# A change to a kernel

A Trainium2 kernel in raw Bass. Each change is traced through the code before it is run; then its result is given, and at the end why.

## The inputs

From the reference program:

~~~python
D_MODEL = 1024
BATCH = 1
SEQ = 512
DEPTH = 1
D_A = D_MODEL
CONV_A_WIDTH = 3
D_R = (D_MODEL * 5) // 4
N_RG_BLOCKS = 10
RG_BLOCK = D_R // N_RG_BLOCKS
CONV_R_WIDTH = 4
RG_C = 8.0
SPLITS = (D_A, 2 * D_A, 3 * D_A, 3 * D_A + D_R, 3 * D_A + 2 * D_R, 3 * D_A + 2 * D_R + D_MODEL)
D_IN = 3 * D_A + 2 * D_R + 2 * D_MODEL
N_EXPERTS = 16
N_GROUPS = 4
EXPERTS_PER_GROUP = N_EXPERTS // N_GROUPS
TOP_K = 2
D_FF_EXPERT = D_MODEL // 2
DN_ALPHA = (2.0 * DEPTH) ** 0.25
DN_BETA = (8.0 * DEPTH) ** -0.25
LN_EPS = 1e-5
kernel_name = 'hybrid_conv_rglru_grouped_moe_deepnorm'
_drawn_inputs = setup_inputs
def setup_inputs(seed: int = 0) -> dict:
    key = jax.random.key(seed)
    ks = jax.random.split(key, 24)
    def nrm(k, shape, scale):
        return jax.random.normal(k, shape, jnp.float32) * scale
    u = jax.random.uniform(ks[10], (DEPTH, D_R), jnp.float32, minval=0.9, maxval=0.999)
    p = u ** (1.0 / RG_C)
    rg_lambda = jnp.log(p) - jnp.log1p(-p)
    return {
        'x': nrm(ks[0], (BATCH, SEQ, D_MODEL), 1.0),
        'w_in': nrm(ks[1], (DEPTH, D_MODEL, D_IN), D_MODEL ** -0.5),
        'conv_a_w': nrm(ks[2], (DEPTH, CONV_A_WIDTH, D_A), CONV_A_WIDTH ** -0.5),
        'w_branch_a': nrm(ks[3], (DEPTH, D_A, D_MODEL), DN_BETA * D_A ** -0.5),
        'conv_r_w': nrm(ks[4], (DEPTH, CONV_R_WIDTH, D_R), CONV_R_WIDTH ** -0.5),
        'conv_r_b': nrm(ks[5], (DEPTH, D_R), 0.01),
        'w_rg_a': nrm(ks[6], (DEPTH, N_RG_BLOCKS, RG_BLOCK, RG_BLOCK), RG_BLOCK ** -0.5),
        'b_rg_a': nrm(ks[7], (DEPTH, N_RG_BLOCKS, RG_BLOCK), 0.01),
        'w_rg_x': nrm(ks[8], (DEPTH, N_RG_BLOCKS, RG_BLOCK, RG_BLOCK), RG_BLOCK ** -0.5),
        'b_rg_x': nrm(ks[9], (DEPTH, N_RG_BLOCKS, RG_BLOCK), 0.01),
        'rg_lambda': rg_lambda,
        'w_branch_r': nrm(ks[11], (DEPTH, D_R, D_MODEL), DN_BETA * D_R ** -0.5),
        'w_out': nrm(ks[12], (DEPTH, D_MODEL, D_MODEL), DN_BETA * D_MODEL ** -0.5),
        'ln1_g': 1.0 + nrm(ks[13], (DEPTH, D_MODEL), 0.02),
        'ln1_b': nrm(ks[14], (DEPTH, D_MODEL), 0.02),
        'w_router': nrm(ks[15], (D_MODEL, N_EXPERTS), D_MODEL ** -0.5),
        'b_router': nrm(ks[16], (N_EXPERTS,), 0.01),
        'w_exp_gate': nrm(ks[17], (DEPTH, N_EXPERTS, D_MODEL, D_FF_EXPERT), D_MODEL ** -0.5),
        'w_exp_up': nrm(ks[18], (DEPTH, N_EXPERTS, D_MODEL, D_FF_EXPERT), D_MODEL ** -0.5),
        'w_exp_down': nrm(ks[19], (DEPTH, N_EXPERTS, D_FF_EXPERT, D_MODEL), DN_BETA * D_FF_EXPERT ** -0.5),
        'ln2_g': 1.0 + nrm(ks[20], (DEPTH, D_MODEL), 0.02),
        'ln2_b': nrm(ks[21], (DEPTH, D_MODEL), 0.02),
    }
def setup_inputs(seed=0):
    import zlib
    import numpy as np
    out = dict(_drawn_inputs(seed))
    spreads = {}
    factors = {'b_rg_a': 84.043, 'b_rg_x': 32.393, 'ln2_g': 25.722, 'ln2_b': 23.947, 'conv_r_b': 2.717}
    for name, (base, spread) in spreads.items():
        noise = np.random.default_rng([zlib.crc32(name.encode()), seed]).standard_normal(out[name].shape)
        drawn = base * np.exp(spread * noise) if base else spread * noise
        out[name] = __import__('jax').numpy.asarray(drawn.astype(out[name].dtype))
    for name, factor in factors.items():
        out[name] = (out[name] * factor).astype(out[name].dtype)
    return out
~~~

## The kernel

This version passes the check below. Parts that the changes do not touch are left out, as marked.

~~~python
from contextlib import ExitStack
import concourse.bass as bass
from concourse import mybir
P = 128
F32 = mybir.dt.float32
F32R = mybir.dt.float32r
BF16 = mybir.dt.bfloat16
I32 = mybir.dt.int32
U32 = mybir.dt.uint32
ACT = mybir.ActivationFunctionType
ALU = mybir.AluOpType
AX = mybir.AxisListType.X
ds = bass.ds
KIB = 1024
LN_EPS = 1e-5
GELU_A = 0.044715
GELU_S = 2.0 * 0.7978845608028654
class Chain:
    def __init__(self, eng, sem):
        self.eng, self.sem, self.n = eng, sem, 0
    def link(self, ins):
        ins.then_inc(self.sem, 1)
        self.n = self.n + 1
        self.eng.wait_ge(self.sem, self.n)
# ... lines 25 to 30 left out
def trunk_moe(nc, x, w_in, conv_a_w, w_branch_a, conv_r_w, conv_r_b, w_rg_a, b_rg_a, w_rg_x, b_rg_x,
              rg_lambda, w_branch_r, w_out, ln1_g, ln1_b, w_router, b_router,
              w_exp_gate, w_exp_up, w_exp_down, ln2_g, ln2_b, out):
    _, S, D = x.shape
    DR = conv_r_b.shape[1]
    NE, DF = w_exp_gate.shape[1], w_exp_gate.shape[3]
    GRP = 4
    NG = NE // GRP
# ... lines 39 to 47 stand in the diff
    COL_GA, COL_GR = 3 * D + 2 * DR, 4 * D + 2 * DR
    N_XR = 0
    N_A = N_XR + KR
# ... lines 51 to 58 left out
    SH = S // HALVES
    x2 = x.rearrange("a s d -> (a s) d")
    out2 = out.rearrange("a s d -> (a s) d")
    win_v = w_in[0].rearrange("(k p) n -> p k n", p=P)
# ... lines 63 to 70 stand in the diff
            return nc.alloc_sbuf_tensor_at(name, shape, dt, offset=base + int(kib * KIB))
        def sem(name):
            return ctx.enter_context(nc.semaphore(name))
        zbuf = at("zbuf", 0, [P, KR, S])
# ... lines 75 to 82 left out
        zero = at("zero", 92, [P, D])
# ... lines 84 to 102 left out
        x1 = at("x1", 186, [P, TT, D])
        ident = at("ident", 202, [P, P])
        before = at("before", 202.5, [P, P])
        ones = at("ones", 203, [P, P])
        chan = at("chan", 203.5, [P, P])
        wr = at("wr", 204, [P, KD, NE])
        decay = at("decay", 204.5, [P, 8, KR])
# ... lines 110 to 123 stand in the diff
        sel = at("sel", 161, [P, TT, NE], BF16)
        r6 = at("r6", 161.25, [P, TT, NG, 6])
        onehot = at("onehot", 155.25, [P, 2, TT, NE])
# ... lines 127 to 133 left out
        xe = at("xe", 138, [P, D])
        xe_hi = at("xe_hi", 142, [P, KD, P], F32R)
        xe_lo = at("xe_lo", 146, [P, KD, P], F32R)
        sg = at("sg", 150, [P, DF])
        hb = at("hb", 152, [P, DF])
        hT_hi = at("hT_hi", 154, [P, KF, P], F32R)
# ... lines 140 to 148 stand in the diff
        ps6 = [psC[0][:, 0, :], psC[0][:, 1, :], psC[1][:, 0, :], psC[1][:, 1, :], psB[0], psB[1]]
        back_ps = [pairs[2], pairs[2], pairs[0], pairs[1]]
        x_landed = [sem(f"x_landed{t}") for t in range(TT)]
# ... lines 152 to 154 left out
        masks = sem("masks")
        pool_step = sem("pool_step")
# ... lines 157 to 166 left out
        tile_done = sem("tile_done")
# ... lines 168 to 206 left out
        x1_done = sem("x1_done")
# ... lines 208 to 210 left out
        lmax_done = sem("lmax_done")
        exp_done = sem("exp_done")
        sel_done = sem("sel_done")
# ... lines 214 to 221 stand in the diff
        gu_lo = sem("gu_lo")
        gu_used = sem("gu_used")
        d_hi = sem("d_hi")
        d_lo = sem("d_lo")
        d_used = sem("d_used")
        xe_landed = sem("xe_landed")
        xe_t = sem("xe_t")
        xe_h = sem("xe_h")
        xe_l = sem("xe_l")
        silu_done = sem("silu_done")
        h_done = sem("h_done")
        h_t = sem("h_t")
        h_h = sem("h_h")
# ... lines 235 to 248 stand in the diff
        C_CR = lambda k, j: 3 * KD + k * KR + j
        C_CB = 3 * KD + 4 * KR
# ... lines 251 to 253 left out
        def load_expert(sp, b, s, expert=None, again=False):
            if again or b > 0:
                if s < 4:
                    sp.wait_ge(gu_lo, b * 4 + (s - 3))
                else:
                    sp.wait_ge(d_lo, b * 2 + (s - 5))
            if expert is not None:
                sp.wait_ge(gu_lo, 4 * NE)
            e = b if expert is None else expert
            w = (w_exp_gate, w_exp_up, w_exp_down)[s // 2]
            w = w[0, e] if isinstance(e, int) else w[0, ds(e, 1)].rearrange("a k n -> (a k) n")
            if s < 4:
                src = w.rearrange("(k p) n -> p k n", p=P)[:, 4 * (s % 2):4 * (s % 2) + 4, :]
            else:
                src = w.rearrange("(k p) n -> p k n", p=P)[:, :, (s - 4) * DF:(s - 3) * DF]
            sp.dma_start(est[s][:], src).then_inc(e_landed[s], 16)
        @block.sync
        def _(sp):
            for t in range(TT):
                sp.dma_start(x1[:, t, :], x2[t * P:(t + 1) * P, :]).then_inc(x_landed[t], 16)
# ... lines 274 to 322 left out
            for n in range(HALVES * KD):
# ... lines 324 to 331 left out
                if n == 4:
                    load_expert(sp, 0, 2)
                if n == 6:
                    for q, v in enumerate((ln1_g, ln1_b)):
# ... lines 336 to 344 stand in the diff
            with sp.Fori(3, NE) as b:
                for s in range(4):
                    load_expert(sp, b, s, again=True)
# ... lines 348 to 351 left out
            sp.wait_ge(plan_done, 2)
            more = sp.value_load(plan[0:1, 7:8], min_val=0, max_val=BLOCKS - NE)
            with sp.If(more > 0):
                with sp.Fori(0, more) as i:
                    e = sp.value_load(plan[0:1, ds(i, 1)], min_val=0, max_val=NE - 1)
                    for s in range(6):
# ... lines 358 to 366 stand in the diff
            nc.gpsimd.memset(ones[:], 1.0).then_inc(pool_step, 1)
            nc.gpsimd.memset(zero[:], 0.0).then_inc(pool_step, 1)
            nc.gpsimd.iota(iota_e[:], pattern=[[1, NE]], base=0, channel_multiplier=0,
                           allow_small_or_imprecise_dtypes=True).then_inc(pool_step, 1)
            nc.gpsimd.iota(slots[:], pattern=[[1, P]], base=0, channel_multiplier=0,
                           allow_small_or_imprecise_dtypes=True).then_inc(pool_step, 1)
            pool.wait_ge(pool_step, 4)
            nc.gpsimd.affine_select(out=ident[:], in_=ones[:], compare_op=ALU.is_equal, fill=0.0,
                                    base=0, pattern=[[-1, P]], channel_multiplier=1).then_inc(masks, 1)
            nc.gpsimd.affine_select(out=before[:], in_=ones[:], compare_op=ALU.is_gt, fill=0.0,
                                    base=0, pattern=[[1, P]], channel_multiplier=-1).then_inc(masks, 1)
# ... lines 378 to 446 stand in the diff
            for t in range(TT):
                pe.wait_ge(x_landed[t], 16)
                for k in range(KD):
                    mm = pe.transpose(pairs[t][:, k // 4, (k % 4) * P:(k % 4 + 1) * P],
                                      x1[:, t, k * P:(k + 1) * P], ident[:])
                mm.then_inc(xt_t, 1)
            pe.wait_ge(rows_landed, 16 * 6)
            pe.wait_ge(xt_lo, TT)
            pe.transpose(psB[0][:, 0:NROW], rows[0:NROW, :], ident[0:NROW, 0:NROW]).then_inc(chan_t, 1)
            def product(bank, stat, moving, K, ready=None):
                (s_hi, s_lo), (m_hi, m_lo) = stat, moving
                for k in range(K):
# ... lines 459 to 462 left out
                    mm = pe.matmul(bank, s_lo[:, k, :], m_hi[:, k, :], start=False, stop=(k == K - 1))
                return mm
            def tile(N, p, bank, moving, K=KD, ready=None):
                pe.wait_ge(w_lo, N + 1)
                product(bank, (whi[p], wlo[p]), moving, K, ready).then_inc(tile_done, 1)
# ... lines 468 to 539 left out
            def warm(n, bank=psB[1]):
                for _ in range(n):
                    pe.matmul(bank, ehi[0][:, 0, 0:P], ehi[0][:, 0, :], start=True, stop=True)
# ... lines 543 to 574 left out
            warm(3)
            x1_back(3)
            router(2)
            warm(2)
# ... lines 579 to 585 stand in the diff
                              start=(q == 0), stop=False)
                pe.matmul(psB[1][:, t * NE:(t + 1) * NE], before_b[:], sel[:, t, :], start=(t == 0), stop=True)
            for q in range(TT):
                mm = pe.matmul(psB[1][:, TT * NE:(TT + 1) * NE], ones_b[:], sel[:, q, :],
# ... lines 590 to 597 stand in the diff
                mm.then_inc(xe_t, 1)
            def gate_up(b, first=False):
                pe.wait_ge(xe_l, b + 1)
                for s in range(4):
# ... lines 602 to 604 left out
                    for k in range(4):
# ... lines 606 to 608 left out
                        mm = pe.matmul(psA[s // 2], xe_lo[:, q, :], ehi[s][:, k, :], start=False,
                                       stop=(q == KD - 1))
                    mm.then_inc(gu_used, 1)
            def hidden_t(b, first=False):
# ... lines 613 to 615 left out
                for k in range(KF):
                    mm = pe.transpose(psC[1][:, 0, k * P:(k + 1) * P], hb[:, k * P:(k + 1) * P], ident[:])
                mm.then_inc(h_t, 1)
            def down(b, first=False):
                pe.wait_ge(h_l, b + 1)
                for s in range(2):
                    if not first:
                        pe.wait_ge(y_evac, b * 2 + (s - 1))
                    pe.wait_ge(d_lo, b * 2 + (s + 1))
                    for k in range(KF):
                        pe.matmul(psB[s], hT_hi[:, k, :], ehi[4 + s][:, k, :], start=(k == 0), stop=False)
                        pe.matmul(psB[s], hT_hi[:, k, :], elo[4 + s][:, k, :], start=False, stop=False)
# ... lines 628 to 642 stand in the diff
            gate_up(1)
            rows_t(2)
# ... lines 645 to 655 left out
            pe.wait_ge(plan_done, 2)
            more = pe.value_load(plan[0:1, 7:8], min_val=0, max_val=BLOCKS - NE)
            with pe.If(more > 0):
                with pe.Fori(0, more) as i:
                    rows_t(i + NE)
# ... lines 661 to 680 stand in the diff
            def hi(N, p, K=KD, first=False):
                n, half = N
                act.wait_ge(w_landed[p], half * 16 + 16)
                if not first:
                    act.wait_ge(tile_done, n - 1)
                A(whi[p][:, 0:K, :], wst[p][:, 0:K, :], ACT.Copy).then_inc(w_hi, 1)
            for t in range(TT):
                act.wait_ge(xt_t, t + 1)
                A(xT_hi[:, :, t * P:(t + 1) * P], pairs[t][:].rearrange("p a (b c) -> p (a b) c", c=P),
                  ACT.Copy).then_inc(xt_hi, 1)
# ... lines 691 to 694 left out
            A(decay[:, 1, :], chan[:, C_LAM:C_LAM + KR], ACT.Abs).then_inc(decay_act, 1)
            act.wait_ge(decay_act, 1)
            A(decay[:, 2, :], decay[:, 1, :], ACT.Exp, scale=-1.0).then_inc(decay_act, 1)
            def conv_start(j, p, first=False):
                act.wait_ge(tile_done, j + 1)
                if not first:
                    act.wait_ge(ix_done, j - 1)
                A(xc[p][:], psA[p], ACT.Identity, bias=_col(chan, C_CB, j),
                  scale=_col(chan, C_CR(3, 0), j)).then_inc(xc_start, 1)
# ... lines 704 to 741 left out
            with act.Fori(0, KD // 2) as i:
                for q in range(2):
                    j, m = 2 * i + q, 3 * q
                    N = lambda n: (6 * i + (N_A + m + n), 3 * i + (N_A + m + n) // 2)
                    act.wait_ge(tile_done, 6 * i + (N_A + m + 1))
                    act.wait_ge(v_done, j)
                    A(tmp[0][:], ps6[m], ACT.Copy).then_inc(c_read, 1)
# ... lines 749 to 752 left out
                    A(tmp[2][:], tmp[1][:], ACT.Identity, bias=0.0, scale=_col(chan, C_CA(2, 0), j)).then_inc(t_start, 1)
                    if q == 0:
                        A(tf[:, ds(i * QC, QC)], zf[:, ds(i * QC, QC)], ACT.Tanh, scale=-0.5)
                        A(zf[:, ds(i * QC, QC)], zf[:, ds(i * QC, QC)], ACT.Exp).then_inc(a_done, 1)
# ... lines 757 to 763 stand in the diff
                    A(_tile(ya, 2 * i + p), psA[p], ACT.Copy).then_inc(ya_done, 1)
                    hi((2 * i + (N_BA + p + 2), i + (N_BA + p + 2) // 2), p)
                    if p == 0:
                        act.wait_ge(a_done, i + 1)
                        A(tf[:, ds(i * QC, QC)], tf[:, ds(i * QC, QC)], ACT.Sqrt).then_inc(sq_done, 1)
            act.wait_ge(bt_done, 4)
            with act.Fori(0, KR // 2) as i:
                for p in range(2):
                    j = 2 * i + p
                    act.wait_ge(tile_done, 2 * i + (N_YR + p + 1))
                    act.wait_ge(hg_done, 2 * i)
                    A(yr[p][:], psB[p], ACT.Copy).then_inc(y_sq, 1)
                    hi((2 * i + (N_YR + p + 2), i + (N_YR + p + 2) // 2), p)
                    act.wait_ge(y_q, j + 1)
                    A(tmp[2][:], tmp[1][:], ACT.Sigmoid, scale=GELU_S * GELU_A).then_inc(y_sig, 1)
            def hg_round(j):
                act.wait_ge(hg_done, j + 1)
                A(_tile(hg_hi, j), _tile(ibuf, j), ACT.Copy).then_inc(hg_h, 1)
            act.wait_ge(hg_done, KR)
            with act.Fori(0, KD // 2) as i:
                for p in range(2):
                    act.wait_ge(tile_done, 2 * i + (N_GA + p + 1))
                    act.wait_ge(m_done, 2 * i + p)
                    A(tmp[6][:], psA[p], ACT.Sigmoid).then_inc(ga_read, 1)
# ... lines 788 to 839 left out
            act.wait_ge(tile_done, N_END)
# ... lines 841 to 849 left out
            A(r16[1][:], r16[0][:], ACT.Exp).then_inc(exp_done, 1)
            def rows_round(b, first=False):
                act.wait_ge(xe_t, b + 1)
                if not first:
                    act.wait_ge(gu_used, b * 4)
                A(xe_hi[:], psC[0][:].rearrange("p a (k c) -> p (a k) c", c=P), ACT.Copy).then_inc(xe_h, 1)
            def silu(b, first=False):
# ... lines 857 to 859 left out
                A(sg[:], psA[0], ACT.Silu).then_inc(silu_done, 1)
            def hidden_round(b, first=False):
                act.wait_ge(h_t, b + 1)
                if not first:
                    act.wait_ge(d_used, b * 2)
# ... lines 865 to 878 stand in the diff
                e_round(b + 1, 1)
                silu(b, first)
# ... lines 881 to 883 left out
                for s in range(2):
                    if prev:
                        e_round(b, 4 + s)
                        y_out(b - 1, s, first_prev)
                hidden_round(b, first)
            turn(0, prev=False, first=True)
            turn(1, first_prev=True)
            with act.Fori(2, NE - 1) as b:
                turn(b)
            silu(NE - 1)
            e_round(NE - 1, 4)
            y_out(NE - 2, 0)
            hidden_round(NE - 1)
            e_round(NE - 1, 5)
            y_out(NE - 2, 1)
            for s in range(2):
                y_out(NE - 1, s)
            act.wait_ge(plan_done, 2)
            more = act.value_load(plan[0:1, 7:8], min_val=0, max_val=BLOCKS - NE)
            with act.If(more > 0):
                with act.Fori(0, more) as i:
# ... lines 905 to 907 left out
                    rows_round(b)
                    silu(b)
                    for s in range(2):
                        e_round(b, 4 + s)
# ... lines 912 to 920 stand in the diff
        def _(dve):
            V = nc.vector
# ... lines 923 to 935 left out
            V.tensor_copy(chan[:, 0:NROW], psB[0][:, 0:NROW]).then_inc(chan_ready, 1)
            lo(1, 1)
            dve.wait_ge(decay_act, 2)
            e, s1, s2, acc = (decay[:, n, :] for n in (2, 3, 4, 5))
# ... lines 940 to 1063 left out
            def br(i, last):
                for p in range(2):
# ... lines 1066 to 1070 left out
                    V.tensor_tensor(tmp[1][:], tmp[0][:], _tile(ya, j), ALU.add).then_inc(mf_done, 1)
# ... lines 1072 to 1084 left out
            def e_rest_part(s, part):
                dve.wait_ge(gu_hi, s + 1)
                h = slice(2 * part, 2 * part + 2)
                ins = V.tensor_tensor(elo[s][:, h, :], est[s][:, h, :], ehi[s][:, h, :], ALU.subtract)
                if part == 1:
                    ins.then_inc(gu_lo, 1)
            def residual(t):
                dve.wait_ge(y_t, t + 1)
                for h in range(2):
                    ins = V.scalar_tensor_tensor(x1[:, t, h * S:(h + 1) * S], x1[:, t, h * S:(h + 1) * S],
                                                 ALPHA, psC[t % 2][:, h, :], ALU.mult, ALU.add)
                ins.then_inc(res_done, 1)
# ... lines 1097 to 1110 stand in the diff
                dve.wait_ge(std_done, count)
                chain.link(V.reciprocal(stat[:, 32 + u:32 + u + n], stat[:, 30 + u:30 + u + n]))
                for v in range(u, u + n):
                    ins = V.scalar_tensor_tensor(stat[:, 34 + v:35 + v], stat[:, 32 + v:33 + v],
# ... lines 1115 to 1118 left out
            def scale_rows(row, src, u, gb, done):
                chain.link(V.scalar_tensor_tensor(row, src, stat[:, 24 + 2 * u:25 + 2 * u], gb[:, 0, :],
                                                  ALU.subtract, ALU.mult))
                V.scalar_tensor_tensor(row, row, stat[:, 38 + u:39 + u], gb[:, 1, :],
                                       ALU.mult, ALU.add).then_inc(done, 1)
# ... lines 1124 to 1149 left out
            dve.wait_ge(x1_done, TT)
# ... lines 1151 to 1153 left out
            def b16(v):
                return v[:].unsqueeze(2).to_broadcast([P, TT, NE])
            def tt(o, a, b, op):
# ... lines 1157 to 1163 stand in the diff
               brow[:].unsqueeze(1).to_broadcast([P, TT, NE]), ALU.add)
            red(r1[0][:], r16[0][:], ALU.max)
            V.tensor_tensor(r16[0][:], r16[0][:], b16(r1[0]), ALU.subtract).then_inc(lmax_done, 1)
# ... lines 1167 to 1193 left out
            oh1, oh2 = (onehot[:, n] for n in range(2))
            first_of(oh1, r1[6], pm[:], NE, r1[5], chosen[:, 0])
            chain.link(V.scalar_tensor_tensor(pm[:], oh1, -4.0, pm[:], ALU.mult, ALU.add))
            red(r1[7][:], pm[:], ALU.max)
            first_of(oh2, r1[8], pm[:], NE, r1[7], chosen[:, 0])
# ... lines 1199 to 1219 stand in the diff
            chain.link(V.tensor_tensor_scan(inc, ones[:, 0:NE], ext, 0.0, ALU.mult, ALU.add))
            tt(bb, inc, ext, ALU.subtract)
            tt(bb, bb, iota_e[:], ALU.subtract)
# ... lines 1223 to 1227 left out
            for n in range(2):
                ins = V.tensor_tensor(chosen[:, n], onehot[:, n], row[:], ALU.mult)
            chain.link(ins)
            red(rowsum[:], chosen[:], ALU.add)
            V.tensor_copy(dest[:], rowsum[:]).then_inc(dest_done, 1)
            more_n = BLOCKS - NE
            below, owner = chosen[:].rearrange("p a t e -> p (a t) e")[:, 0:more_n], rowsum[:].rearrange("p a t -> p (a t)")[:, 0:more_n]
            dve.wait_ge(dest_done, 1)
            tt(below, inc.unsqueeze(1).to_broadcast([P, more_n, NE]),
               iota_e[:, 0:more_n].unsqueeze(2).to_broadcast([P, more_n, NE]), ALU.is_le)
# ... lines 1238 to 1246 stand in the diff
                V.tensor_tensor(xe_lo[:], psC[0][:].rearrange("p a (k c) -> p (a k) c", c=P), xe_hi[:],
                                ALU.subtract).then_inc(xe_l, 1)
            def hidden(b, first=False):
# ... lines 1250 to 1253 left out
                V.tensor_tensor(hb[:], sg[:], psA[1], ALU.mult).then_inc(h_done, 1)
# ... lines 1255 to 1277 left out
            dve.wait_ge(plan_done, 2)
            more = dve.value_load(plan[0:1, 7:8], min_val=0, max_val=BLOCKS - NE)
            with dve.If(more > 0):
                with dve.Fori(0, more) as i:
# ... lines 1282 to 1284 left out
                    rows_rest(b)
                    hidden(b)
# ... lines 1287 to 1307 stand in the diff
    act.wait_ge(var_done, count + 1)
    act.activation(stat[:, 30 + u:30 + u + n], stat[:, 28 + u:28 + u + n], ACT.Sqrt).then_inc(std_done, 1)
# ... lines 1310 to 1336 left out
~~~

## The check

Each version is built for the chip and then run in the instruction-level simulator with its race detector on. The run must end, and the outputs must be finite and agree with the reference within bounds. A version can fail by a data race, a semaphore race, a deadlock, NaN or inf, wrong values, a read of memory that it has not written, or a refusal by the build. The simulator fills memory that was never written with NaN and refuses most reads of bytes that still belong to an earlier tile.

## Change 1, to the kernel above

~~~diff
--- before.py
+++ after.py
@@ -39,9 +39,8 @@
     KD, KR, KF = D // P, DR // P, DF // P
     TT = S // P
     ALPHA = 2.0 ** 0.25
-    HEAD = P * 5 // 8
     BLOCKS = NE + (2 * S - 1) // (P + 1)
-    ZEROS = 16 * 2 * BLOCKS
+    TRASH = S
     assert (S, D, DR, NE, DF) == (512, 1024, 1280, 16, 512)
     COL_H, COL_B, COL_C = 0, D, 2 * D
     COL_XR, COL_YR = 3 * D, 3 * D + DR
@@ -63,8 +62,9 @@
     wba_v = w_branch_a[0].rearrange("(k p) n -> p k n", p=P)
     wbr_v = w_branch_r[0].rearrange("(k p) n -> p k n", p=P)
     wout_v = w_out[0].rearrange("(k p) n -> p k n", p=P)
-    xs = nc.dram_tensor("xs", (BLOCKS * P, D), F32, kind="Internal").ap()
-    ys = nc.dram_tensor("ys", (BLOCKS * P, D), F32, kind="Internal").ap()
+    x1d = nc.dram_tensor("x1d", (S, D), F32, kind="Internal").ap()
+    acc = nc.dram_tensor("acc", (S + P, D), F32, kind="Internal").ap()
+    tab = nc.dram_tensor("tab", (BLOCKS * P, 2), I32, kind="Internal").ap()
     with ExitStack() as ctx:
         base = (nc.sbuf_base + 31) // 32 * 32
         def at(name, kib, shape, dt=F32):
@@ -110,14 +110,20 @@
         brow = at("brow", 204.875, [P, NE])
         iota_e = at("iota_e", 204.9375, [P, NE])
         stat = at("stat", 206, [P, 48])
-        gates = at("gates", 205.125, [P, 2, TT])
         dest = at("dest", 205.1875, [P, 2, TT], U32)
         ones_b = at("ones_b", 205.5, [P, P], BF16)
         before_b = at("before_b", 205.75, [P, P], BF16)
-        slots = at("slots", 206.25, [P, P])
-        alpha_i = at("alpha_i", 206.75, [P, P])
+        slots = at("slots", 206.25, [P, P], BF16)
+        pick = at("pick", 206.5, [P, 2, TT, 2], I32)
+        pick_w = at("pick_w", 206.5, [P, 2, TT, 2])
+        lists = at("lists", 206.625, [P, BLOCKS, 2], I32)
+        listed_w = at("listed_w", 206.625, [P, BLOCKS, 2])
+        vacant = at("vacant", 207, [P, BLOCKS, 2], I32)
         plan = at("plan", 205.25, [P, 8], I32)
-        full = at("full", 205.3125, [P, BLOCKS], I32)
+        pick0 = at("pick0", 205.28125, [P, 2], U32)
+        cur = at("cur", 205.3125, [P, 1], I32)
+        keys = at("keys", 205.34375, [P, 2, TT])
+        tokid = at("tokid", 205.375, [P, TT, 2], BF16)
         r16 = [at(f"r16_{i}", 154 + 0.25 * i, [P, TT, NE]) for i in range(20)]
         r4 = [at(f"r4_{i}", 159.5 + 0.0625 * i, [P, TT, NG]) for i in range(8)]
         r1 = [at(f"r1_{i}", 160 + 0.015625 * 2 * i, [P, TT]) for i in range(16)]
@@ -140,9 +146,8 @@
         hT_lo = at("hT_lo", 156, [P, KF, P], F32R)
         yb = at("yb", 158, [P, D])
         ln2_gb = at("ln2_gb", 162, [P, 2, D])
-        block0 = at("block0", 152, [P, TT, P])
-        diag = at("diag", 104, [P, 2, TT, P])
-        yg = at("yg", 0, [P, 2, TT, D])
+        chosen_by = at("chosen_by", 152, [P, 2, TT, P], BF16)
+        xa = at("xa", 0, [P, TT, D])
         pairs = [ctx.enter_context(nc.psum_tensor(f"ps{n}", [P, 2, S], F32)) for n in "CDAB"]
         psC = pairs[0:2]
         psA, psB = ([pair[:, i, :] for i in range(2)] for pair in pairs[2:4])
@@ -214,8 +219,17 @@
         pos_done = sem("pos_done")
         dest_done = sem("dest_done")
         plan_done = sem("plan_done")
-        zero_done = sem("zero_done")
+        trash_zeroed = sem("trash_zeroed")
+        tab_cleared = sem("tab_cleared")
+        x1_stored = sem("x1_stored")
+        acc_seeded = sem("acc_seeded")
+        key_done = sem("key_done")
+        by_done = sem("by_done")
+        pick_t = sem("pick_t")
+        pick_done = sem("pick_done")
         scat = sem("scat")
+        lists_landed = sem("lists_landed")
+        cur_done = sem("cur_done")
         dve_step = sem("dve_step")
         e_landed = [sem(f"e_landed{s}") for s in range(6)]
         gu_hi = sem("gu_hi")
@@ -235,14 +249,8 @@
         h_l = sem("h_l")
         y_evac = sem("y_evac")
         y_stored = sem("y_stored")
-        y_rest_stored = sem("y_rest_stored")
-        all_stored = sem("all_stored")
         ln2_landed = sem("ln2_landed")
         got = [sem(f"got{t}") for t in range(TT)]
-        diag_done = sem("diag_done")
-        picked0 = sem("picked0")
-        block0_done = sem("block0_done")
-        sum_done = sem("sum_done")
         out_ready = sem("out_ready")
         stored = sem("stored")
         C_CA = lambda k, j: k * KD + j
@@ -336,9 +344,16 @@
                         sp.dma_start(ln1_gb[:, q, :], v.to_broadcast([P, D])).then_inc(ln1_landed, 16)
                 if n in (7, 9, 11):
                     load_expert(sp, 0, (n - 1) // 2)
-            for s in range(6):
+            for s in range(2):
+                load_expert(sp, 1, s)
+            for t in range(TT):
+                sp.wait_ge(x1_done, t + 1)
+                sp.dma_start(x1d[t * P:(t + 1) * P, :], x1[:, t, :]).then_inc(x1_stored, 16)
+            for s in range(2, 6):
                 if s == 5:
-                    sp.wait_ge(xe_landed, 32)
+                    sp.wait_ge(xe_landed, 16)
+                    for t in range(TT):
+                        sp.dma_start(acc[t * P:(t + 1) * P, :], x1[:, t, :]).then_inc(acc_seeded, 16)
                 load_expert(sp, 1, s)
             for s in range(4):
                 load_expert(sp, 2, s)
@@ -358,9 +373,12 @@
                         load_expert(sp, i + NE, s, expert=e, again=True)
             for n, v in enumerate((ln2_g, ln2_b)):
                 sp.dma_start(ln2_gb[:, n, :], v.to_broadcast([P, D])).then_inc(ln2_landed, 16)
+            sp.wait_ge(y_stored, (more + NE) * 16)
+            for t in range(TT):
+                sp.dma_start(xa[:, t, :], acc[t * P:(t + 1) * P, :]).then_inc(got[t], 16)
             for t in range(TT):
                 sp.wait_ge(out_ready, t + 1)
-                sp.dma_start(out2[t * P:(t + 1) * P, :], yg[:, 0, t, :]).then_inc(stored, 16)
+                sp.dma_start(out2[t * P:(t + 1) * P, :], xa[:, t, :]).then_inc(stored, 16)
             sp.wait_ge(stored, 16 * TT)
         @block.gpsimd
         def _(pool):
@@ -378,69 +396,65 @@
             pool.wait_ge(masks, 2)
             nc.gpsimd.tensor_copy(before_b[:], before[:]).then_inc(masks, 1)
             nc.gpsimd.tensor_copy(ones_b[:], ones[:]).then_inc(masks, 1)
-            with pool.Fori(0, BLOCKS) as b:
-                pool.wait_ge(tile_done, b + 1)
-                pool.dma_start(xs[ds(b * P, P), :], zero[:]).then_inc(zero_done, 16)
-            with pool.Fori(0, NE) as b:
-                pool.wait_ge(tile_done, b + (BLOCKS + 1 - NE))
-                pool.dma_start(ys[ds(b * P + HEAD, P - HEAD), :], zero[HEAD:P, :]).then_inc(zero_done, 16)
-            with pool.Fori(NE, BLOCKS) as b:
-                pool.dma_start(ys[ds(b * P, P), :], zero[:]).then_inc(zero_done, 16)
-            pool.wait_ge(zero_done, ZEROS)
+            for n in range(2):
+                nc.gpsimd.iota(pick[:, n, :, 0], pattern=[[P, TT]], base=0,
+                               channel_multiplier=1).then_inc(masks, 1)
+            nc.gpsimd.iota(tokid[:, :, 0], pattern=[[0, TT]], base=0, channel_multiplier=1,
+                           allow_small_or_imprecise_dtypes=True).then_inc(masks, 1)
+            nc.gpsimd.iota(tokid[:, :, 1], pattern=[[P, TT]], base=0, channel_multiplier=0,
+                           allow_small_or_imprecise_dtypes=True).then_inc(masks, 1)
+            nc.gpsimd.iota(vacant[:, :, 0], pattern=[[0, BLOCKS]], base=TRASH,
+                           channel_multiplier=1).then_inc(masks, 1)
+            nc.gpsimd.memset(vacant[:, :, 1], 0).then_inc(masks, 1)
+            pool.wait_ge(masks, 10)
+            pool.dma_start(acc[S:S + P, :], zero[:]).then_inc(trash_zeroed, 16)
+            pool.dma_start(tab.rearrange("(b p) w -> p b w", p=P), vacant[:]).then_inc(tab_cleared, 16)
+            pool.wait_ge(tab_cleared, 16)
+            pool.wait_ge(trash_zeroed, 16)
+            def gather(idx):
+                pool.indirect_dma_start(out=xe[:], out_offset=None, in_=x1d,
+                                        in_offset=bass.IndirectOffsetOnAxis(ap=idx, axis=0),
+                                        bounds_check=S - 1, oob_is_err=False).then_inc(xe_landed, 16)
+            def scatter_add(idx, n_before):
+                pool.wait_ge(y_evac, n_before * 2 + 2)
+                if not (isinstance(n_before, int) and n_before == 0):
+                    pool.wait_ge(y_stored, n_before * 16)
+                pool.indirect_dma_start(out=acc, out_offset=bass.IndirectOffsetOnAxis(ap=idx, axis=0),
+                                        in_=yb[:], in_offset=None, bounds_check=S + P - 1,
+                                        compute_op=ALU.add).then_inc(y_stored, 16)
+            pool.wait_ge(x1_stored, 16 * TT)
+            pool.wait_ge(pick_done, 1)
+            gather(pick0[:, 0:1])
             pool.wait_ge(dest_done, 1)
-            for t in range(TT):
-                for n in range(2):
+            for n in range(2):
+                for t in range(TT):
                     pool.indirect_dma_start(
-                        out=xs, out_offset=bass.IndirectOffsetOnAxis(ap=dest[:, n, t:t + 1], axis=0),
-                        in_=x1[:, t, :], in_offset=None).then_inc(scat, 16)
+                        out=tab, out_offset=bass.IndirectOffsetOnAxis(ap=dest[:, n, t:t + 1], axis=0),
+                        in_=pick[:, n, t, :], in_offset=None).then_inc(scat, 16)
+                if n == 0:
+                    pool.wait_ge(xe_t, 1)
+                    pool.wait_ge(pick_done, 2)
+                    gather(pick0[:, 1:2])
             pool.wait_ge(scat, 16 * 2 * TT)
-            def part_of(dram, b, r0, n):
-                if isinstance(b, int):
-                    return dram[b * P + r0:b * P + r0 + n, :]
-                return dram[ds(b * P + r0, n), :]
-            def load_rows(b, first=False):
-                if not first:
-                    pool.wait_ge(xe_t, b)
-                    pool.wait_ge(xe_t, 2)
-                pool.dma_start(xe[0:HEAD, :], part_of(xs, b, 0, HEAD)).then_inc(xe_landed, 16)
-                if first:
-                    pool.dma_start(xe[HEAD:P, :], part_of(xs, b, HEAD, P - HEAD)).then_inc(xe_landed, 16)
-                    return
-                flag = pool.value_load(full[0:1, ds(b, 1)], min_val=0, max_val=1)
-                with pool.If(flag > 0):
-                    pool.dma_start(xe[HEAD:P, :], part_of(xs, b, HEAD, P - HEAD)).then_inc(xe_landed, 16)
-                with pool.If(flag < 1):
-                    pool.dma_start(xe[HEAD:HEAD + 1, :], part_of(xs, b, HEAD, 1)).then_inc(xe_landed, 16)
-            def store_rest(b):
-                pool.wait_ge(y_evac, b * 2 + 2)
-                pool.wait_ge(y_evac, 2)
-                pool.dma_start(part_of(ys, b, HEAD, 1), yb[HEAD:HEAD + 1, :]).then_inc(y_rest_stored, 16)
-                flag = pool.value_load(full[0:1, ds(b, 1)], min_val=0, max_val=1)
-                with pool.If(flag > 0):
-                    pool.dma_start(part_of(ys, b, HEAD + 1, P - HEAD - 1), yb[HEAD + 1:P, :]
-                                   ).then_inc(y_rest_stored, 16)
-                with pool.If(flag < 1):
-                    pool.dma_start(part_of(ys, b, P - 1, 1), yb[P - 1:P, :]).then_inc(y_rest_stored, 16)
-            load_rows(1, first=True)
+            pool.dma_start(lists[:], tab.rearrange("(b p) w -> p b w", p=P)).then_inc(lists_landed, 16)
+            pool.wait_ge(lists_landed, 16)
+            pool.wait_ge(acc_seeded, 16 * TT)
+            for b in range(2, NE):
+                pool.wait_ge(xe_t, b)
+                gather(lists[:, b, 0:1].bitcast(U32))
+                scatter_add(lists[:, b - 2, 0:1].bitcast(U32), b - 2)
+            for b in range(NE - 2, NE):
+                scatter_add(lists[:, b, 0:1].bitcast(U32), b)
             pool.wait_ge(plan_done, 2)
-            load_rows(2)
-            with pool.Fori(3, NE) as b:
-                load_rows(b)
-                store_rest(b - 3)
-            for b in range(NE - 3, NE):
-                store_rest(b)
             more = pool.value_load(plan[0:1, 7:8], min_val=0, max_val=BLOCKS - NE)
             with pool.If(more > 0):
                 with pool.Fori(0, more) as i:
-                    load_rows(i + NE)
-                    store_rest(i + NE)
-            pool.wait_ge(all_stored, 1)
-            for t in range(TT):
-                for n in range(2):
-                    pool.indirect_dma_start(
-                        out=yg[:, n, t, :], out_offset=None, in_=ys,
-                        in_offset=bass.IndirectOffsetOnAxis(ap=dest[:, n, t:t + 1], axis=0)
-                    ).then_inc(got[t], 16)
+                    pool.wait_ge(xe_t, i + NE)
+                    pool.wait_ge(y_stored, (i + NE) * 16)
+                    nc.gpsimd.tensor_copy(cur[:], lists[:, ds(i + NE, 1), 0]).then_inc(cur_done, 1)
+                    pool.wait_ge(cur_done, i + 1)
+                    gather(cur[:].bitcast(U32))
+                    scatter_add(cur[:].bitcast(U32), i + NE)
         @block.tensor
         def _(pe):
             pe.wait_ge(masks, 2)
@@ -579,7 +593,7 @@
             router(3)
             warm(30)
             pe.wait_ge(sel_done, 1)
-            pe.wait_ge(masks, 4)
+            pe.wait_ge(masks, 8)
             for t in range(TT):
                 for q in range(t):
                     pe.matmul(psB[1][:, t * NE:(t + 1) * NE], ones_b[:], sel[:, q, :],
@@ -590,8 +604,9 @@
                                start=(q == 0), stop=(q == TT - 1))
             mm.then_inc(pos_done, 1)
             def rows_t(b):
-                pe.wait_ge(xe_landed, b * 32)
-                pe.wait_ge(xe_l, b)
+                pe.wait_ge(xe_landed, b * 16 + 16)
+                if not (isinstance(b, int) and b == 0):
+                    pe.wait_ge(xe_l, b)
                 for k in range(KD):
                     mm = pe.transpose(psC[0][:, k // 4, (k % 4) * P:(k % 4 + 1) * P],
                                       xe[:, k * P:(k + 1) * P], ident[:])
@@ -628,15 +643,16 @@
                         mm = pe.matmul(psB[s], hT_lo[:, k, :], ehi[4 + s][:, k, :], start=False,
                                        stop=(k == KF - 1))
                     mm.then_inc(d_used, 1)
-            warm(8, psB[0])
-            pe.wait_ge(block0_done, 1)
-            for k in range(KD):
+            warm(4, psB[0])
+            for e in range(2):
+                pe.wait_ge(by_done, e + 1)
                 for t in range(TT):
-                    mm = pe.matmul(psC[0][:, k // 4, (k % 4) * P:(k % 4 + 1) * P],
-                                   x1[:, t, k * P:(k + 1) * P], block0[:, t, :],
+                    mm = pe.matmul(psA[e][:, 0:2], chosen_by[:, e, t, :], tokid[:, t, :],
                                    start=(t == 0), stop=(t == TT - 1))
-            mm.then_inc(xe_t, 1)
-            warm(11, psB[0])
+                mm.then_inc(pick_t, 1)
+            warm(24, psB[0])
+            rows_t(0)
+            warm(9, psB[0])
             gate_up(0, first=True)
             rows_t(1)
             hidden_t(0, first=True)
@@ -661,20 +677,6 @@
                     gate_up(i + NE)
                     hidden_t(i + NE)
                     down(i + NE)
-            pe.wait_ge(diag_done, 1)
-            for t in range(TT):
-                if t == TT - 1:
-                    pe.wait_ge(y_evac, (more + NE) * 2)
-                    warm(18, psB[0])
-                for h in range(2):
-                    pe.matmul(pairs[t][:, h, :], alpha_i[:], x1[:, t, h * S:(h + 1) * S], start=True, stop=False)
-            for t in range(TT):
-                pe.wait_ge(got[t], 32)
-                for n in range(2):
-                    for h in range(2):
-                        mm = pe.matmul(pairs[t][:, h, :], diag[:, n, t, :], yg[:, n, t, h * S:(h + 1) * S],
-                                       start=False, stop=(n == 1))
-                mm.then_inc(sum_done, 1)
         @block.scalar
         def _(act):
             A = nc.scalar.activation
@@ -757,7 +759,7 @@
                     hi(N(4), m % 2)
                     act.wait_ge(u_done, j + 1)
                     A(_tile(u_hi, j), tmp[3][:], ACT.Copy).then_inc(u_h, 1)
-            act.wait_ge(zero_done, ZEROS)
+            act.wait_ge(trash_zeroed, 16)
             with act.Fori(0, KD // 2) as i:
                 for p in range(2):
                     act.wait_ge(tile_done, 2 * i + (N_BA + p + 1))
@@ -865,14 +867,12 @@
                 A(hT_hi[:], psC[1][:, 0, :].rearrange("p (k c) -> p k c", c=P), ACT.Copy).then_inc(h_h, 1)
             def y_out(b, s, first=False):
                 act.wait_ge(d_used, b * 2 + (s + 1))
-                if not first:
-                    act.wait_ge(y_stored, b * 32)
-                    act.wait_ge(y_rest_stored, b * 32)
-                A(yb[:, s * DF:(s + 1) * DF], psB[s], ACT.Copy).then_inc(y_evac, 1)
-                dst = ys[b * P:(b + 1) * P, :] if isinstance(b, int) else ys[ds(act.snap(b * P), P), :]
-                act.wait_ge(y_evac, b * 2 + (s + 1))
-                act.dma_start(dst[0:HEAD, s * DF:(s + 1) * DF], yb[0:HEAD, s * DF:(s + 1) * DF]
-                              ).then_inc(y_stored, 16)
+                if first:
+                    act.wait_ge(lists_landed, 16)
+                else:
+                    act.wait_ge(y_stored, b * 16)
+                w = listed_w[:, b, 1:2] if isinstance(b, int) else listed_w[:, ds(b, 1), 1]
+                A(yb[:, s * DF:(s + 1) * DF], psB[s], ACT.Copy, scale=w).then_inc(y_evac, 1)
             rows_round(0, first=True)
             def turn(b, prev=True, first=False, first_prev=False):
                 e_round(b + 1, 0)
@@ -912,9 +912,6 @@
                     hidden_round(b)
                     for s in range(2):
                         y_out(b, s)
-            act.wait_ge(y_stored, (more + NE) * 32)
-            act.wait_ge(y_rest_stored, (more + NE) * 32)
-            A(stat[:, 40:41], stat[:, 30:31], ACT.Copy).then_inc(all_stored, 1)
             for t in range(TT):
                 _std(act, 2 + t, var_done, std_done, stat, t % 2, 1)
         @block.vector
@@ -1097,14 +1094,14 @@
             def moments(halves, u):
                 for h, half in enumerate(halves):
                     V.bn_stats(stat[:, 12 * u + 6 * h:12 * u + 6 * h + 6], half).then_inc(stats_done, 1)
-            def variance(u, n, count):
+            def variance(u, n, count, eps=LN_EPS):
                 dve.wait_ge(stats_done, count)
                 for v in range(u, u + n):
                     ins = V.bn_aggr(stat[:, 24 + 2 * v:26 + 2 * v],
                                     stat[:, 12 * v:12 * v + 12].rearrange("p (a c) -> p a c", c=6))
                 chain.link(ins)
                 for v in range(u, u + n):
-                    ins = V.tensor_scalar(stat[:, 28 + v:29 + v], stat[:, 25 + 2 * v:26 + 2 * v], LN_EPS, 0.25,
+                    ins = V.tensor_scalar(stat[:, 28 + v:29 + v], stat[:, 25 + 2 * v:26 + 2 * v], eps, 0.25,
                                           ALU.add, ALU.mult)
                 ins.then_inc(var_done, 1)
             def rstd(u, n, count):
@@ -1157,7 +1154,6 @@
                 chain.link(V.tensor_tensor(o, a, b, op))
             def red(o, a, op):
                 chain.link(V.tensor_reduce(o, a, AX, op))
-            k0, key = r1[3], r1[4]
             ex, iota3 = r16[1], iota_e[:].unsqueeze(1).to_broadcast([P, TT, NE])
             dve.wait_ge(logit_done, TT)
             tt(r16[0][:], psB[0][:, 0:TT * NE].rearrange("p (t e) -> p t e", e=NE),
@@ -1199,21 +1195,31 @@
             V.tensor_tensor(sel[:], oh1, oh2, ALU.add).then_inc(sel_done, 1)
             tt(r1[9][:], r1[5][:], r1[7][:], ALU.add)
             chain.link(V.reciprocal(r1[10][:], r1[9][:]))
-            V.tensor_tensor(gates[:, 0, :], r1[5][:], r1[10][:], ALU.mult)
-            tt(gates[:, 1, :], r1[7][:], r1[10][:], ALU.mult)
-            V.tensor_tensor(k0[:], oh1[:, :, 0], oh2[:, :, 0], ALU.add).then_inc(picked0, 1)
+            dve.wait_ge(masks, 6)
+            for n in range(2):
+                chain.link(V.scalar_tensor_tensor(pick_w[:, n, :, 1], r1[5 + 2 * n][:], 1.0 / ALPHA, r1[10][:],
+                                                  ALU.mult, ALU.mult))
+            dve.wait_ge(sel_done, 1)
+            for e in range(2):
+                ins = V.tensor_scalar(keys[:, e, :], sel[:, :, e], -1000.0, 1000.0, ALU.mult, ALU.add)
+            chain.link(ins)
             dve.wait_ge(pos_done, 1)
-            dve.wait_ge(sel_done, 1)
             cnt, ext, inc, bb = (r16[n][:, 0, :] for n in (9, 10, 11, 12))
             pos, row = r16[13], r16[14]
-            V.tensor_copy(pos[:], psB[1][:, 0:TT * NE].rearrange("p (t e) -> p t e", e=NE))
-            dve.wait_ge(picked0, 1)
-            V.tensor_scalar(key[:], k0[:], -1000.0, 1000.0, ALU.mult, ALU.add)
+            at_pos = psB[1][:, 0:TT * NE].rearrange("p (t e) -> p t e", e=NE)
+            for e in range(2):
+                V.tensor_tensor(keys[:, e, :], keys[:, e, :], at_pos[:, :, e], ALU.add).then_inc(key_done, 1)
+            for e in range(2):
+                dve.wait_ge(key_done, e + 1)
+                for t in range(TT):
+                    ins = V.tensor_scalar(chosen_by[:, e, t, :], slots[:], keys[:, e, t:t + 1], None, ALU.is_equal)
+                ins.then_inc(by_done, 1)
+            V.tensor_copy(pos[:], at_pos)
             chain.link(V.tensor_copy(cnt, psB[1][:, TT * NE:(TT + 1) * NE]))
-            tt(key[:], key[:], pos[:, :, 0], ALU.add)
-            for t in range(TT):
-                ins = V.tensor_scalar(block0[:, t, :], slots[:], key[:, t:t + 1], None, ALU.is_equal)
-            ins.then_inc(block0_done, 1)
+            for e in range(2):
+                dve.wait_ge(pick_t, e + 1)
+                V.tensor_scalar(pick0[:, e:e + 1], psA[e][:, 0:1], psA[e][:, 1:2],
+                                None, ALU.add).then_inc(pick_done, 1)
             chain.link(V.tensor_scalar(ext, cnt, float(P), None, ALU.is_gt))
             for n in range(2, TT):
                 chain.link(V.scalar_tensor_tensor(ext, cnt, float(n * P), ext, ALU.is_gt, ALU.add))
@@ -1238,9 +1244,7 @@
             red(owner, below, ALU.add)
             chain.link(V.tensor_scalar(owner, owner, float(NE - 1), None, ALU.min))
             chain.link(V.tensor_copy(plan[:, 0:more_n], owner))
-            chain.link(V.memset(full[:], 1))
-            V.tensor_scalar(full[:, 0:NE], cnt, float(HEAD), None, ALU.is_gt).then_inc(plan_done, 1)
-            V.tensor_copy(plan[:, 7:8], inc[:, NE - 1:NE]).then_inc(plan_done, 1)
+            V.tensor_copy(plan[:, 7:8], inc[:, NE - 1:NE]).then_inc(plan_done, 2)
             e_rest(0, 5)
             def rows_rest(b):
                 dve.wait_ge(xe_h, b + 1)
@@ -1287,21 +1291,17 @@
                     e_rest(b, 4)
                     e_rest(b, 5)
                     hidden_rest(b)
-            for t in range(TT):
-                for n in range(2):
-                    V.tensor_scalar(diag[:, n, t, :], ident[:], gates[:, n, t:t + 1], None, ALU.mult)
-            V.tensor_scalar(alpha_i[:], ident[:], ALPHA, None, ALU.mult).then_inc(diag_done, 1)
             dve.wait_ge(ln2_landed, 32)
             def summed(t):
-                dve.wait_ge(sum_done, t + 1)
-                moments([pairs[t][:, h, :] for h in range(2)], t % 2)
-                variance(t % 2, 1, 2 * TT + 2 * t + 2)
+                dve.wait_ge(got[t], 16)
+                moments(_halves(xa[:, t, :], S), t % 2)
+                variance(t % 2, 1, 2 * TT + 2 * t + 2, LN_EPS / ALPHA ** 2)
             summed(0)
             for t in range(TT):
                 if t + 1 < TT:
                     summed(t + 1)
                 rstd(t % 2, 1, 3 + t)
-                scale_rows(yg[:, 0, t, :], pairs[t][:].rearrange("p a s -> p (a s)"), t % 2, ln2_gb, out_ready)
+                scale_rows(xa[:, t, :], xa[:, t, :], t % 2, ln2_gb, out_ready)
 def _halves(row, S):
     return [row[:, h * S:(h + 1) * S] for h in range(2)]
 def _std(act, count, var_done, std_done, stat, u, n):
~~~

### Trace

1. The hunks, in order.
- Constants: `HEAD` and `ZEROS` go; `TRASH = S` = 512; `BLOCKS` = 16 + 1023//129 = 23.
- DRAM: `xs`, `ys` become `x1d` [512,1024], `acc` [640,1024] and `tab` [2944,2].
- SBUF: `slots` becomes BF16; new `pick`/`pick_w`, `lists`/`listed_w`, `vacant`, `pick0`, `cur`, `keys`, `tokid`, `chosen_by`, `xa`; `gates`, `alpha_i`, `full`, `block0`, `diag`, `yg` go.
- Semaphores: ten new, seven removed.
- SP: stores x1 to `x1d`, seeds `acc`, loads `xa` at the end.
- Pool: iotas, token table, gathers and accumulating scatters.
- PE: `masks` 8, `tokid` matmuls into psA, `rows_t(0)`, no final sum.
- ACT: weighted `y_out`, `trash_zeroed` wait.
- DVE: keys, `pick0`, plan, final norm on `xa`.

2. Do the small tensors overlap? `plan` 205.25 to 205.28125; `pick0` 8 bytes from there; `cur` at 205.3125; `keys` 32 bytes, 205.34375 to 205.375; `tokid` 16 bytes from 205.375; `ones_b` at 205.5. `stat` ends at 206.1875. `slots` is 256 bytes, 206.25 to 206.5. `pick` is 64 bytes, `lists` 184 bytes from 206.625 to below 206.81, `vacant` 184 bytes from 207 to below 207.19. The old top was 207.25, so the end shrinks. `chosen_by` is 2*4*128*2 = 2048 bytes, 152 to 154, exactly the range of `block0`. No overlap.

3. Masks. The increments are 2 selects, 2 copies, 2 `pick` iotas (6), 2 `tokid` iotas (8), the `vacant` iota and memset (10). DVE waits 6 before writing `pick_w[:, n, :, 1]`, PE waits 8 before reading `tokid`, Pool waits 10 before its DMA reads. `pick` column 0 and `pick_w` column 1 are different bytes. Each threshold matches its producer. `zero` was complete at `pool_step` 4.

4. Does the removed `zero_done` wait expose `zero`? The only DMA now reading `zero` increments `trash_zeroed`, and ACT waits for 16 of it at the same place. Closed.

5. Choice for blocks 0 and 1. `keys` is 1000 - 1000*sel, plus position. A chosen token has its position; others are at least 1000. `slots` 0..127 is exact in bf16. With `tokid` = (p, 128t), the matmul gives p and 128t per slot, both exact in bf16. DVE adds `psA[e][:, 0:1]` and the pointer scalar `psA[e][:, 1:2]`. Is that two PSUM inputs? The Trainium skill's PSUM page allows one PSUM tensor input and says pointer scalars do not count. Legal. An empty slot gives token 0, a finite row.

6. psA hazards. Its earlier user is `back_ps` for tiles 0 and 1; PE is past `sel_done`, which follows the router results. The e=1 matmul writes psA[1] while DVE may read psA[0]: other bank. `gate_up(0)` writes psA after `xe_l` 1, issued on DVE behind both `pick_done` instructions. The warms use psB[0], while DVE reads positions from psB[1]. `down(0)` also follows the DVE reads.

7. First gather. Pool waits `x1_stored` 64 and `pick_done` 1. SP stores x1 after `load_expert(sp, 1, 0)` and `(1, 1)`, which wait for `gu_lo` 1 and 2. Could these need the gather? They come from expert 0's remainder for slots 0 and 1. Those lines are left out, but `e_rest(0, 5)` is printed ahead of `rows_rest`, and the earlier slots belong ahead of it. No printed line closes a cycle.
Gather 1 waits `xe_t` 1, so PE has read `xe`. SP at s == 5 waits `xe_landed` 16; before it, s == 4 needs `d_lo` 1. Neither needs `acc_seeded`, so the seed is issued and Pool goes on.

8. The table. `vacant` rows are (512+p, 0), cleared under `tab_cleared`. The 8 scatters wait for `dest_done`, which on DVE follows the chained `pick_w` writes. `lists` is loaded after `scat` 128. ACT's first `y_out` waits `lists_landed`. Does that deadlock? Before that Pool needs `x1_stored` 64, `xe_t` 1, `pick_done` 2, `dest_done` and `scat` 128; none depends on `y_out`.

9. Gathers by `lists`. Index 512+p exceeds `bounds_check=S - 1`, with `oob_is_err=False`, so the row is skipped and `xe` keeps an old finite row: blocks 0 and 1 filled all 128. Is garbage added? The weight is 0 and the destination is the trash row 512+p, at most 639. The DMA page says duplicates in one accumulating scatter lose additions. Within a block one expert's tokens are distinct, and trash rows are distinct by p.

10. Accumulates on the same row across DMAs must be separated. `scatter_add(n)` waits `y_stored` n*16: n=1 waits 16, n=15 waits 240. The first follows `acc_seeded` 64 and `trash_zeroed`. Ordered by full completion counts.

11. `yb`. `y_out(b)` waits `y_stored` b*16, so scatter b-1 has read it; scatter b waits `y_evac` 2b+2. Pool's order at b=2 is gather 2 (`xe_t` 2), scatter 0. At b=3: gather 3, after scatter 0 was issued, which needs `y_out(0)` in ACT's turn 1. PE needs gather 3 only at `rows_t(3)`, after `gate_up(2)`; turn 1 needs `gate_up(1)` and `down(0)`, already issued. The middle trips repeat this and scatters 14 and 15 follow the loop. No cycle.

12. Extra blocks, i=0: Pool waits `xe_t` 16 and `y_stored` 256, copies block 16's indices into `cur`, waits `cur_done` 1, gathers (`xe_landed` 272); PE's `rows_t(16)` waits 272. The next trip's `y_stored` 272 protects `cur`. ACT's `listed_w[:, ds(b, 1), 1]` is a [P,1] scale; the ScalarE page permits a pointer scale, and `_col(chan, ..., j)` in a loop is already such an operand.

13. Plan. `.then_inc(plan_done, 2)` replaces two increments of 1. Is it legal? The Trainium skill's overview says that compute semaphores increment by 1. Whether that forbids 2 at the builder is not shown; the count reaches the awaited 2. The earlier `plan` columns are chained, so the values are ordered. This stays a residual risk of refusal.

14. Final norm. `acc` = x1 + sum(g/ALPHA * y); the reference row is ALPHA times it, so epsilon divided by ALPHA squared is exact algebra. SP waits `y_stored` (more+16)*16 before reading `acc`. `xa` spans 0 to 16 KiB, inside old `yg`, and all expert work is finished by then. `got[t]` 16 precedes `moments`; `stats_done` counts stay 2TT+2t+2. `scale_rows` in place has a chain wait between its two writes, and the store waits `out_ready`.

15. Names. DVE binds a local `acc` from `decay`; only SP and Pool use the DRAM `acc`, so that shadowing does not reach them.

16. Weighing: no race, wrong index or cycle follows from the printed lines. The riskiest new access is the repeated accumulation into `acc`, closed by `pool.wait_ge(y_stored, n_before * 16)`. The remaining doubts are the increment of 2 and operand rules at the build. The forecast is a pass.

Verdict before the run: it passes the check (chance of passing: 79 in 100).

### Result

The version read memory that it had not written, or went out of bounds.

~~~text
RuntimeError: Attempt to read data for sbuf tensor pick_102 (id: 59) accessed memory that's potentially conflicting with
  - pick_w_103 (line 71, 
~~~

## Trying a fix

The message says that a read through `pick` met bytes claimed by `pick_w`. The suffix 102 and id 59 belong to `pick`, 103 to `pick_w`; line 71 stands in the `pick_w` entry, and the rest is cut. Change 1 allocates both tensors at 206.5. The iotas write column 0 through `pick`, DVE writes column 1 through `pick_w`, and the scatters read both columns with `in_=pick[:, n, t, :]`. Trace step 3 separated the written bytes but missed this joint read. `dest_done` orders it, so another wait cannot help. One tensor must own the bytes, with an F32 view for the weights. The same slip stands at 206.625: DMA fills `lists`, while ACT reads `listed_w`. Bitcast views cure both pairs and leave every use unchanged.

~~~diff
--- before.py
+++ after.py
@@ -116,7 +116,7 @@
         slots = at("slots", 206.25, [P, P], BF16)
         pick = at("pick", 206.5, [P, 2, TT, 2], I32)
-        pick_w = at("pick_w", 206.5, [P, 2, TT, 2])
+        pick_w = pick[:].bitcast(F32)
         lists = at("lists", 206.625, [P, BLOCKS, 2], I32)
-        listed_w = at("listed_w", 206.625, [P, BLOCKS, 2])
+        listed_w = lists[:].bitcast(F32)
         vacant = at("vacant", 207, [P, BLOCKS, 2], I32)
         plan = at("plan", 205.25, [P, 8], I32)
~~~

Both views keep their shape, element size and byte addresses, but now every access names the owning tensor, so the ownership refusal should end for `pick` and for `lists`. No semaphore count or space total changes. The new risk is a bitcast view with a dynamic slice in `listed_w[:, ds(b, 1), 1]`. The accumulating scatters and the final norm may not have run yet and could hide a second fault. A pass remains likelier. Chance of passing: 75 in 100.

The patched version passed the check.

The patched version passed, so the build and simulator accept both bitcast views, the dynamic slice of `listed_w` included; it was not run on a chip. The patch keeps addresses, bits, instructions and waits, so the program does the same as before and only the check is quiet. It gives up nothing of the change. That `lists` alone would have been refused is not proven, since no run tested that line alone.

## Why change 1 failed

The deciding rule comes from the stated check and the message: in most reads, bytes last written under one tensor's name may not be read under another's. Before the change, the gate weights had an F32 tensor of their own, `gates`, and the scatter sent rows of `x1`, so no transfer read two owners' bytes.

For the chip the change in `pick` is only one of naming: address, element size and bits stay the same, and `dest_done` follows the chained weight writes. By the code, only the checker objects to this pair.

The trace in hindsight. Step 2 is where it went wrong. It asked "Do the small tensors overlap?", listed `pick` and `lists`, and ended "No overlap", never placing `pick_w` or `listed_w`, which have the same offsets. Step 8 checked the ordering of the table scatter, but not the owning name of the second column. Step 12 accepted `listed_w[:, ds(b, 1), 1]` as a pointer scale without noting that no printed line writes `listed_w`. Writing the owner's name beside every written column would have shown both before the run.

Step 13's doubt about `.then_inc(plan_done, 2)` did not decide the case. The patched version keeps that line and passed, so neither the build nor the simulator refuses this increment of 2. Step 16 named only the increment of 2 and the build's operand rules as remaining doubts and omitted the aliases.

To carry over. When a change allocates a second tensor at an existing offset to view the same bytes, in another dtype or in the same one, compare, column by column, the name that last wrote the bytes with the name that reads them. Correct ordering does not satisfy this checker; a `bitcast` of the one tensor does.
